# A change to a kernel

A Trainium2 kernel in Tile for eight cores. Each change is traced through the code before it is run; then its result is given, and at the end why.

## The inputs

From the reference program:

~~~python
D_MODEL = 1024
BATCH = 1
SEQ = 256
DEPTH = 2
N_MIXERS = 2
ALPHA = (2 * DEPTH) ** 0.25
BETA = (8 * DEPTH) ** -0.25
LN_EPS = 1e-5
D_FF = 2816
GM_WIDTH = 3 * D_MODEL
GM_CHUNK = 128
GM_GROUPS = 16
GM_GCH = GM_WIDTH // GM_GROUPS
HEAD_DIM = 64
N_HEADS = D_MODEL // HEAD_DIM
N_KV = 4
HPG = N_HEADS // N_KV
CMP_BLOCK = 32
CMP_STRIDE = 16
CMP_HIDDEN = 256
SLC_BLOCK = 64
SLC_TOP = 16
WINDOW = 512
Q_BLOCK = 128
ROPE_THETA = 10000.0
NEG = -1e30
NSA_COLS = N_HEADS * HEAD_DIM + 6 * N_KV * HEAD_DIM + 3 * N_HEADS
kernel_name = 'hybrid_gmlp_nsa_macaron_deepnorm'
_first_inputs = setup_float32
_narrow_inputs = setup_float32
_drawn_inputs = setup_float32
def setup_float32(seed: int = 0) -> dict:
    key = jax.random.key(0)
    kx, k0, k1 = jax.random.split(key, 3)
    out = {'x': jax.random.normal(kx, (BATCH, SEQ, D_MODEL), jnp.float32)}
    out.update(_layer(k0, 'l0_', 0))
    out.update(_layer(k1, 'l1_', 1))
    return out
def setup_float32(seed=0):
    import zlib
    import numpy as np
    out = dict(_first_inputs(seed))
    spreads = {}
    factors = {'l0_ln1_g': 5.372,
     'l0_ln1_b': 5.1,
     'l0_gm_ln_g': 8.0,
     'l0_gm_ln_b': 8.0,
     'l0_ln2_g': 5.856,
     'l0_ln2_b': 5.371,
     'l0_ln3_g': 5.567,
     'l0_ln3_b': 5.403,
     'l1_ln1_g': 5.599,
     'l1_ln1_b': 5.219,
     'l1_nsa_cmp_pe_k': 8.0,
     'l1_nsa_cmp_w1_k': 2.751,
     'l1_nsa_cmp_pe_v': 19.074,
     'l1_ln2_g': 28.674,
     'l1_ln2_b': 27.176,
     'l1_ln3_g': 31.964,
     'l1_ln3_b': 30.361}
    for name, (base, spread) in spreads.items():
        noise = np.random.default_rng([zlib.crc32(name.encode()), seed]).standard_normal(out[name].shape)
        drawn = base * np.exp(spread * noise) if base else spread * noise
        out[name] = __import__('jax').numpy.asarray(drawn.astype(out[name].dtype))
    for name, factor in factors.items():
        out[name] = (out[name] * factor).astype(out[name].dtype)
    return out
def setup_float32(seed=0):
    out = dict(_narrow_inputs(seed))
    wider = {'l1_ln2_g': 4.68, 'l1_ln2_b': 4.68, 'l1_ln3_g': 6.34, 'l1_ln3_b': 6.35}
    for name, times in wider.items():
        mean = out[name].mean()
        out[name] = (mean + times * (out[name] - mean)).astype(out[name].dtype)
    return out
def setup_float32(seed=0):
    import zlib
    import numpy as np
    out = dict(_drawn_inputs(seed))
    spreads = {}
    factors = {}
    for name, (base, spread) in spreads.items():
        noise = np.random.default_rng([zlib.crc32(name.encode()), seed]).standard_normal(out[name].shape)
        drawn = base * np.exp(spread * noise) if base else spread * noise
        out[name] = __import__('jax').numpy.asarray(drawn.astype(out[name].dtype))
    for name, factor in factors.items():
        out[name] = (out[name] * factor).astype(out[name].dtype)
    return out
def setup_inputs():
    return {k: jnp.asarray(v).astype(jnp.bfloat16) for k, v in setup_float32(0).items()}
~~~

## The kernel

This version passes the check below.

~~~python
import math
import ml_dtypes
import numpy as np
import concourse.bass as bass
from concourse import mybir
BF = mybir.dt.bfloat16
FH = mybir.dt.float16
F32 = mybir.dt.float32
ACT = mybir.ActivationFunctionType
ALU = mybir.AluOpType
AX = mybir.AxisListType
ENG = mybir.EngineType
GROUPS = [list(range(8))]
ALPHA = 4.0 ** 0.25
EPS = 1e-5
NSUB = 6
CORES = ("core_a", "core_b", "hbm")
def input_shard_spec():
    spec = {}
    for l in (0, 1):
        for f in (1, 2):
            spec[f"l{l}_ffn{f}_w_out"] = (CORES, None)
    spec["l0_gm_ln_g"] = (CORES,)
    spec["l0_gm_ln_b"] = (CORES,)
    spec["l0_gm_w_s"] = (CORES, None, None)
    spec["l0_gm_b_s"] = (CORES, None)
    spec["l0_gm_w_out"] = (CORES, None)
    spec["l1_nsa_w_out"] = (CORES, None)
    return spec
def _consts():
    p = np.arange(128)
    eye = np.eye(128, dtype=np.float32)
    causal = np.where(p[None, :] <= p[:, None], 0.0, -1e30).astype(np.float32)
    n = np.arange(16)
    cm = []
    for x in (0, 1):
        t = 128 * x + p
        ok = (16 * n + 31)[None, :] <= t[:, None]
        ok &= (n < 15)[None, :]
        cm.append(np.tile(np.where(ok, 0.0, -1e30).astype(np.float32), (1, 2)))
    tril = (p[None, :] <= p[:, None]).astype(np.float32)
    cb = np.concatenate([causal, causal, cm[0], cm[1], tril], axis=1)
    ce = np.concatenate([eye, 0.5 * eye], axis=1)
    bm = ((p[:, None] // 8) == (p[None, :] // 8)).astype(np.float32) / 8.0
    cs = np.concatenate([bm, np.zeros((128, 1)), np.full((128, 1), EPS), np.full((128, 1), -0.5)], axis=1)
    freq = (10000.0 ** (-np.arange(32, dtype=np.float32) / np.float32(32))).astype(np.float32)
    cols = []
    for x in (0, 1):
        ang = (128 * x + p).astype(np.float32)[:, None] * freq[None, :]
        c, s = np.cos(ang), np.sin(ang)
        c64 = np.concatenate([c, c], axis=1)
        s64 = np.concatenate([-s, s], axis=1)
        cols.append(np.concatenate([0.125 * c64, 0.125 * c64, c64, c64], axis=1))
        cols.append(np.concatenate([0.125 * s64, 0.125 * s64, s64, s64], axis=1))
    angc = (16 * n + 31).astype(np.float32)[None, :] * freq[p % 32][:, None]
    cols += [np.cos(angc), np.sin(angc)]
    cols.append((p >= 31).astype(np.float32)[:, None])
    cf = np.concatenate(cols, axis=1).astype(np.float32)
    return ce.astype(ml_dtypes.bfloat16), cb.astype(ml_dtypes.bfloat16), cs.astype(np.float32), cf
NEED = {0: 0, 1: 7, 2: 13, 3: 19, 4: 33, 5: 39}
PACE = {("R", 0, 0): 2, ("R", 0, 1): 2, ("G", 0, 0): 3, ("G", 0, 1): 1}
for _i in (2, 3, 4, 5):
    for _X in (0, 1):
        PACE["R", _i, _X] = 3
FFN_AT = {-1: 1, 2: 1, 3: 1, 7: 1}
AT = {1: {-1: 1, 2: 1, 4: 1, 5: 1}, 2: FFN_AT, 3: FFN_AT, 4: {-1: 1, 0: 1, 1: 1, 2: 1}, 5: FFN_AT}
class Kern:
    def __init__(self, tc, ins, outs):
        self.tc, self.nc, self.ins, self.out = tc, tc.nc, ins, outs[0]
    def mm(self, out, lhsT, rhs, start, stop):
        return self.nc.tensor.matmul(out, lhsT, rhs, start=start, stop=stop)
    def ps(self, shape, dt=F32, tag="mm"):
        return self.psum[tag].tile(shape, dt, name=tag, tag=tag)
    def wk(self, shape, dt, tag):
        pool = self.work1 if tag in ("ra", "rb", "hx", "hq", "pexp", "pb", "pT", "pc", "gsq", "gz", "gwr", "part0", "part1", "gv0", "gv1", "gu0", "gu1") else self.work
        return pool.tile(shape, dt, name=tag, tag=tag)
    def load(self, out, in_):
        d = self.nc.sync.dma_start(out=out, in_=in_)
        if self.gate is not None:
            info = mybir.DependencyInfo(mybir.DependencyClass.Sync, mybir.DependencyReason.DATA)
            self.tc.add_manual_dep(d.ins, self.gate.ins.name, info, reason="paced load")
    def release(self, n, gate):
        self.gate = gate
        for _ in range(min(n, len(self.loads))):
            self.loads.pop(0)()
        self.gate = None
    def ffn_chunks(self, l, f):
        ins, pid = self.ins, self.pid
        src = ins[f"l{l}_ffn{f}_w_in"].rearrange("(a p) f -> p a f", p=128)
        s2 = ins[f"l{l}_ffn{f}_w_out"]
        def win(a, q):
            def go():
                if (a, q) == (0, 0):
                    self.w[f"ffn{l}{f}"] = (self.fw.tile([128, 8, 2, 352], BF, name="wi", tag="wi"),
                                            self.fw.tile([128, 3, 1024], BF, name="wo", tag="wo"))
                wi = self.w[f"ffn{l}{f}"][0]
                self.load(wi[:, a:a + 4, q, :], src[:, a:a + 4, bass.ds(pid * 352 + 2816 * q, 352)])
            return go
        def wo2():
            wo = self.w[f"ffn{l}{f}"][1]
            self.load(wo[:, 0:2, :], s2[0:256, :].rearrange("(a p) f -> p a f", p=128))
            self.load(wo[0:96, 2, :], s2[256:352, :])
        return [win(0, 0), win(0, 1), win(4, 0), win(4, 1), wo2]
    def gm_chunks(self):
        ins, pp, pid = self.ins, self.pers, self.pid
        wv = pp.tile([128, 8, 384], BF, name="gwv")
        wu = pp.tile([128, 8, 384], BF, name="gwu")
        wgo = pp.tile([96, 4, 1024], BF, name="gwo")
        ws = pp.tile([128, 2, 128], BF, name="gws")
        gG = pp.tile([128, 384], BF, name="gG")
        gB = pp.tile([128, 384], BF, name="gB")
        bsr = pp.tile([128, 2, 128], BF, name="bsr")
        self.nc.gpsimd.memset(bsr[:], 0.0)
        src = ins["l0_gm_w_in"].rearrange("(a p) f -> p a f", p=128)
        self.w["gm"] = (wv, wu, wgo, ws, gG, gB, bsr)
        def small():
            self.load(self.cb[:], self.cbd[:, :])
            self.load(ws[:], ins["l0_gm_w_s"].rearrange("g t s -> t g s"))
            self.load(gG[:], ins["l0_gm_ln_g"][:].partition_broadcast(128))
            self.load(gB[:], ins["l0_gm_ln_b"][:].partition_broadcast(128))
            self.load(bsr[0:1, :, :], ins["l0_gm_b_s"][:, :].unsqueeze(0))
        def win(w, a, off):
            return lambda: self.load(w[:, a:a + 4, :], src[:, a:a + 4, bass.ds(pid * 384 + off, 384)])
        return [win(wv, 0, 3072), win(wv, 4, 3072), win(wu, 0, 0), win(wu, 4, 0), small,
                lambda: self.load(wgo[:], ins["l0_gm_w_out"].rearrange("(a p) f -> p a f", p=96))]
    def nsa_chunks(self):
        ins, pp, pid = self.ins, self.pers, self.pid
        wn = pp.tile([128, 8, 648], BF, name="wn")
        src = ins["l1_nsa_w_in"].rearrange("(a p) f -> p a f", p=128)
        grp = pid // 2
        w1 = pp.tile([128, 2, 16, 256], BF, name="w1")
        w2 = pp.tile([128, 2, 2, 64], BF, name="w2")
        pe = pp.tile([16, 2, 128], BF, name="pe")
        wno = pp.tile([128, 1024], BF, name="wno")
        self.w["nsa"] = (wn, w1, w2, pe, wno)
        def q():
            self.load(wn[:, :, 0:128], src[:, :, bass.ds(pid * 128, 128)])
            self.load(wn[:, :, 384:390], src[:, :, bass.ds(pid * 6 + 2560, 6)])
        def kv(j, c0):
            return lambda: self.load(wn[:, :, c0:c0 + 64], src[:, :, bass.ds(grp * 64 + 1024 + 256 * j, 64)])
        def small():
            for k, c in enumerate("kv"):
                self.load(pe[:, k, :], ins[f"l1_nsa_cmp_pe_{c}"].rearrange("(j l) d -> j (l d)", l=2))
                self.load(w2[:, k], ins[f"l1_nsa_cmp_w2_{c}"].rearrange("(b p) d -> p b d", p=128))
        def cw(k, h):
            s1 = ins[f"l1_nsa_cmp_w1_{'kv'[k]}"].rearrange("(j l) d h -> (l d) j h", l=2)
            return lambda: self.load(w1[:, k, h:h + 8, :], s1[:, h:h + 8, :])
        return [small] + [cw(k, h) for k in (0, 1) for h in (0, 8)] + [q] + \
            [kv(j, c0) for j, c0 in ((0, 392), (1, 520), (2, 128), (4, 192), (3, 256), (5, 320))] + \
            [lambda: self.load(self.cf[:], self.cfd[:, :]), lambda: self.load(wno[:], ins["l1_nsa_w_out"][:, :])]
    def lnp_chunk(self, i):
        def go():
            l, k = i // 3, i % 3 + 1
            for j, w in enumerate(("g", "b")):
                src = self.ins[f"l{l}_ln{k}_{w}"].rearrange("(g c) -> g c", c=128)
                src = src.unsqueeze(0).broadcast_to([16, 8, 128])
                self.load(self.lnp[:, 2 * i + j, :], src)
        return go
    def setup(self):
        nc, ins, pp = self.nc, self.ins, self.pers
        self.pid = nc.sync.partition_id()
        self.gate = None
        self.w = {}
        ce_np, cb_np, cs_np, cf_np = _consts()
        ced = nc.inline_tensor(ce_np, name="kce")
        csd = nc.inline_tensor(cs_np, name="kcs")
        self.cbd = nc.inline_tensor(cb_np, name="kcb")
        self.cfd = nc.inline_tensor(cf_np, name="kcf")
        ce = pp.tile([128, ce_np.shape[1]], BF, name="ce")
        cs = pp.tile([128, cs_np.shape[1]], F32, name="cs")
        self.cb = pp.tile([128, cb_np.shape[1]], BF, name="cb")
        self.cf = pp.tile([128, cf_np.shape[1]], F32, name="cf")
        self.lnp = pp.tile([128, 12, 128], BF, name="lnp")
        xt = pp.tile([128, 2, 1024], BF, name="xt")
        xres = pp.tile([128, 2, 128], BF, name="xres")
        x = ins["x"]
        nc.scalar.preload_act_table(ACT.Silu)
        nc.scalar.dma_start(out=ce[:], in_=ced[:, :])
        f01 = self.ffn_chunks(0, 1)
        nc.sync.dma_start(out=xt[:, 0, :], in_=x[0, 0:128, :])
        f01[0]()
        f01[1]()
        nc.sync.dma_start(out=xt[:, 1, :], in_=x[0, 128:256, :])
        f01[2]()
        f01[3]()
        f01[4]()
        for X in (0, 1):
            nc.scalar.dma_start(
                out=xres[:, X, :],
                in_=x[0][bass.ds(nc.scalar.partition_id() * 16 + 128 * X, 16), :].rearrange("t (g c) -> (t g) c", c=128))
        nc.scalar.dma_start(out=cs[:], in_=csd[:, :])
        self.lnp_chunk(0)()
        self.loads = self.gm_chunks()
        self.loads.insert(5, self.lnp_chunk(1))
        f02 = self.ffn_chunks(0, 2)
        self.loads += f02 + [self.lnp_chunk(2)] + self.ffn_chunks(1, 1) + [self.lnp_chunk(3)] + self.nsa_chunks() + \
            [self.lnp_chunk(4)] + self.ffn_chunks(1, 2) + [self.lnp_chunk(5)]
        self.nload = len(self.loads)
        self.ident = ce[:, 0:128]
        self.halfI = ce[:, 128:256]
        self.identh = pp.tile([128, 128], FH, name="identh")
        self.causal2 = self.cb[:, 0:256].rearrange("p (h s) -> p h s", h=2)
        self.cmask = [self.cb[:, 256 + 32 * X:288 + 32 * X].rearrange("p (h n) -> p h n", h=2) for X in (0, 1)]
        self.tril = self.cb[:, 320:448]
        self.bm = cs[:, 0:128]
        self.epsc = cs[:, 128:130]
        self.mhalf = cs[:, 130:131]
        self.cos = [self.cf[:, 512 * X:256 + 512 * X] for X in (0, 1)]
        self.sin = [self.cf[:, 256 + 512 * X:512 + 512 * X] for X in (0, 1)]
        self.cosc = self.cf[:, 1024:1040]
        self.sinc = self.cf[:, 1040:1056]
        self.anym = self.cf[:, 1056:1057]
        warm = pp.tile([128, 512], BF, name="warm")
        nc.vector.memset(warm[:], 0.0)
        self.warm = warm
        self.heat(10)
        nc.vector.tensor_copy(self.identh[:], self.ident)
        self.xt, self.xres = xt, xres
        self.x0T = pp.tile([128, 2, 8, 128], BF, name="x0T")
        self.res = [None, None]
    def heat(self, n):
        wp = self.ps([128, 512])
        for _ in range(n):
            self.mm(wp[:], self.warm[:, 0:128], self.warm[:], True, True)
    def xT0(self, X):
        nc = self.nc
        tp = self.ps([128, 8, 128], BF, "s")
        for g in range(8):
            nc.tensor.transpose(tp[:, g, :], self.xt[:, X, g * 128:(g + 1) * 128], self.ident)
        nc.vector.tensor_copy(self.x0T[:, X, 0:4, :], tp[:, 0:4, :])
        nc.scalar.copy(self.x0T[:, X, 4:8, :], tp[:, 4:8, :])
    def split_residual(self, xf, X):
        nc = self.nc
        hi = self.wk([128, 128], BF, f"rhi{X}")
        lo = self.wk([128, 128], BF, f"rlo{X}")
        nc.scalar.mul(hi[:], xf, ALPHA)
        nc.vector.scalar_tensor_tensor(lo[:], xf, ALPHA, hi[:], ALU.mult, ALU.subtract)
        self.res[X] = (hi, lo)
    def xs(self, i, X, g):
        if i == 0:
            return self.x0T[:, X, g, :]
        if i in (1, 4):
            return self.ag[i - 1][X][:].rearrange("p r (t g) -> p (r t) g", g=8)[:, :, g]
        return self.ag[i - 1][X][:, :, g * 16:(g + 1) * 16]
    def bcast(self, dst, src, **kw):
        sem = self.sems[self.nsem]
        self.nsem += 1
        n = self.cc.remote_dma_broadcast_einops(dst, src, remote_sem=sem, **kw)
        self.cc.wait_inc(sem, n, acquire=[dst])
    def rsdt(self, i):
        return FH if i < 5 else BF
    def rsv(self, i, X):
        ap = self.rs[i][X][:]
        return ap if i < 5 else ap.bitcast(BF)
    def out_proj(self, i, X, terms):
        nc = self.nc
        part = self.wk([128, 1024], self.rsdt(i), f"part{X}")
        o = [self.ps([128, 256]) for _ in range(4)]
        nt = len(terms)
        first = nt - 1 if nt == 3 else nt // 2
        order = [(n, k) for n in (0, 1) for k in range(first)] + [(n, k) for n in (0, 1) for k in range(first, nt)] +             [(n, k) for n in (2, 3) for k in range(nt)]
        for q, (n, k) in enumerate(order):
            l, r = terms[k]
            self.mm(o[n][:], l, r[:, n * 256:(n + 1) * 256], k == 0, k == nt - 1)
            if k == nt - 1:
                c = n * 256
                if n % 2:
                    g = nc.scalar.copy(part[:, c:c + 256], o[n][:])
                else:
                    nc.vector.tensor_copy(part[:, c:c + 256], o[n][:])
            if q % 2 and q < len(order) - 1:
                yield
        self.bcast(self.rsv(i, X), part[:], rearrange="R (S t) (g c) -> S (t g) R c", sizes={"t": 16, "g": 8})
        self.release(PACE.get(("R", i, X), 2), g)
    def hmul(self, h, hT, b):
        nc = self.nc
        m = (128, 128, 96)[b]
        sg = self.wk([128, 128], F32, "sg")
        nc.scalar.activation(sg[0:m], h[0][0:m], ACT.Silu)
        nc.vector.tensor_mul(hT[0:m, b, :], sg[0:m], h[1][0:m])
    def ffn(self, i, X, l, f):
        wi, wo = self.w[f"ffn{l}{f}"]
        hT = self.wk([128, 3, 128], BF, f"hT{X}")
        for b in range(3):
            m = (128, 128, 96)[b]
            h = [self.ps([128, 128]), self.ps([128, 128])]
            for q in range(2):
                for g in range(8):
                    self.mm(h[q][0:m, :], wi[:, g, q, b * 128:b * 128 + m], self.xs(i, X, g), g == 0, g == 7)
                if q == 0:
                    yield
            self.hmul(h, hT, b)
            yield
        terms = [(hT[0:m, b, :], wo[0:m, b, :]) for b, m in enumerate((128, 128, 96))]
        yield from self.out_proj(i, X, terms)
    def ffn0_in(self, X, a):
        wi, _ = self.w["ffn01"]
        if a == 0:
            self.h0 = getattr(self, "h0", {})
            self.h0[X] = [self.ps([128, 2, 128], F32, t) for t in (("mm", "mm", "mm"), ("mm", "mm", "y"))[X]]
        for q in range(2):
            for b in range(3):
                m = (128, 128, 96)[b]
                for g in range(a, a + 4):
                    self.mm(self.h0[X][b][0:m, q, :], wi[:, g, q, b * 128:b * 128 + m], self.xs(0, X, g),
                            g == 0 and q == 0, g == 7 and q == 1)
    def ffn0_out(self, X):
        _, wo = self.w["ffn01"]
        hT = self.wk([128, 3, 128], BF, f"hT{X}")
        for b in range(3):
            self.hmul([self.h0[X][b][:, q, :] for q in (0, 1)], hT, b)
        yield from self.out_proj(0, X, [(hT[0:m, b, :], wo[0:m, b, :]) for b, m in enumerate((128, 128, 96))])
    def gm_pre(self):
        nc = self.nc
        wv, wu, wgo, ws, gG, gB, bsr = self.w["gm"]
        wm = self.pers.tile([128, 2, 128], BF, name="gwm")
        self.gwT = self.pers.tile([128, 2, 128], BF, name="gwT")
        for g in range(2):
            nc.vector.tensor_mul(wm[:, g, :], ws[:, g, :], self.tril)
        tp = self.ps([128, 2, 128], BF, "s")
        for g in range(2):
            nc.tensor.transpose(tp[:, g, :], wm[:, g, :], self.ident)
        nc.vector.tensor_copy(self.gwT[:], tp[:])
        self.one0 = self.pers.tile([128, 96], BF, name="one0")
        nc.gpsimd.memset(self.one0[:], 0.0)
        nc.gpsimd.memset(self.one0[0:1, :], 1.0)
    def gm(self, i, X):
        nc = self.nc
        wv, wu, wgo, ws, gG, gB, bsr = self.w["gm"]
        vp = self.ps([128, 384])
        for g in range(8):
            self.mm(vp[:], self.xs(i, X, g), wv[:, g, :], g == 0, g == 7)
            if g == 3:
                yield
        v = self.wk([128, 384], F32, f"gv{X}")
        st = self.wk([128, 2], F32, f"gst{X}")
        sq = self.wk([128, 384], F32, "gsq")
        nc.scalar.activation(v[:], vp[:], ACT.Gelu_apprx_tanh, accum_out=st[:, 0:1])
        gt = nc.vector.scalar_tensor_tensor(sq[:], v[:], 1.0, v[:], ALU.mult, ALU.mult, accum_out=st[:, 1:2])
        self.bcast(self.gst[X][:], st[:], repeat="R p f -> S p R f")
        self.release(PACE.get(("S", i, X), 1), gt)
        yield
        up = self.ps([96, 4, 128])
        for j in range(4):
            for g in range(8):
                self.mm(up[:, j, :], wu[:, g, j * 96:(j + 1) * 96], self.xs(i, X, g), g == 0, g == 7)
            if j == 2:
                s2 = self.wk([128, 2], F32, "gs2")
                nc.vector.tensor_reduce(s2[:], self.gst[X][:].rearrange("p r k -> p k r"), AX.X, ALU.add)
                mu = self.wk([128, 1], F32, "gmu")
                nc.vector.tensor_scalar(mu[:], s2[:, 0:1], 1.0 / 3072, None, ALU.mult)
                e2 = self.wk([128, 1], F32, "ge2")
                nc.vector.tensor_scalar(e2[:], s2[:, 1:2], 1.0 / 3072, EPS, ALU.mult, ALU.add)
                va = self.wk([128, 1], F32, "gva")
                nc.vector.scalar_tensor_tensor(va[:], mu[:], mu[:, 0:1], e2[:], ALU.mult, ALU.subtract, reverse1=True)
                rs = self.wk([128, 1], F32, "grs")
                nc.gpsimd.tensor_tensor(rs[:], va[:], self.mhalf, ALU.pow)
                nc.vector.scalar_tensor_tensor(v[:], v[:], mu[:, 0:1], gG[:], ALU.subtract, ALU.mult)
                z = self.wk([128, 384], FH, "gz")
                nc.vector.tensor_scalar(z[:], v[:], rs[:, 0:1], None, ALU.mult)
            if j == 0 and X == 0:
                self.gm_pre()
            if j < 3:
                yield
        u = self.wk([96, 4, 128], F32, f"gu{X}")
        nc.scalar.activation(u[:], up[:], ACT.Gelu_apprx_tanh)
        sp = self.ps([96, 4, 128])
        for j in range(4):
            cs = slice(j * 96, (j + 1) * 96)
            self.mm(sp[:, j, :], gB[:, cs], self.gwT[:, j // 2, :], j == 0, False)
            self.mm(sp[:, j, :], self.one0[:], bsr[:, j // 2, :], False, False)
        yield
        for j in range(4):
            cs = slice(j * 96, (j + 1) * 96)
            self.mm(sp[:, j, :], z[:, cs], self.gwT[:, j // 2, :], False, j == 3)
        uv = self.wk([96, 4, 128], BF, f"guv{X}")
        for j in (0, 2):
            nc.vector.tensor_mul(uv[:, j:j + 2, :], sp[:, j:j + 2, :], u[:, j:j + 2, :])
        yield
        yield from self.out_proj(i, X, [(uv[:, j, :], wgo[:, j, :]) for j in range(4)])
    def nsa_pre(self):
        nc, pp = self.nc, self.pers
        wn, w1, w2, pe, wno = self.w["nsa"]
        for c0 in (392, 520):
            nc.gpsimd.tensor_copy(wn[:, :, c0 + 64:c0 + 128], wn[:, :, c0:c0 + 64])
        peT = pp.tile([128, 2, 16], BF, name="peT")
        tp = self.ps([128, 2, 16], BF, "s")
        for k in range(2):
            nc.tensor.transpose(tp[:, k, :], pe[:, k, :], self.ident[0:16, 0:16])
        nc.vector.tensor_copy(peT[:], tp[:])
        bp = self.ps([128, 4], F32, "s")
        for k in range(2):
            for hb in range(2):
                for j in range(16):
                    self.mm(bp[:, 2 * k + hb:2 * k + hb + 1], w1[:, k, j, hb * 128:(hb + 1) * 128],
                            peT[:, k, j:j + 1], j == 0, j == 15)
        self.cbias = pp.tile([128, 4], F32, name="cbias")
        nc.vector.tensor_copy(self.cbias[:], bp[:])
        self.w2kd = pp.tile([128, 2, 2, 64], BF, name="w2kd")
        self.w2kr = pp.tile([128, 2, 2, 64], BF, name="w2kr")
        self.w2v = pp.tile([128, 2, 64], BF, name="w2v")
        nc.gpsimd.tensor_scalar(self.w2v[:], w2[:, 1], 0.5, None, ALU.mult)
        for h in range(2):
            nc.gpsimd.tensor_scalar(self.w2kd[:, :, h, :], w2[:, 0], 0.5, None, ALU.mult)
            nc.gpsimd.tensor_scalar(self.w2kr[:, :, h, 0:32], w2[:, 0, :, 32:64], -0.5, None, ALU.mult)
            nc.gpsimd.tensor_scalar(self.w2kr[:, :, h, 32:64], w2[:, 0, :, 0:32], 0.5, None, ALU.mult)
        def zt(shape, name, dt=BF):
            t = pp.tile(shape, dt, name=name)
            nc.gpsimd.memset(t[:], 0.0)
            return t
        self.KC2 = pp.tile([128, 2, 256], BF, name="KC2")
        self.hk = zt([128, 2, 16], "hk", FH)
        self.hv = zt([128, 2, 2, 32], "hv", FH)
        self.Kc = zt([128, 2, 16], "Kc", FH)
        self.vbd = zt([128, 128], "vbd")
        self.pcm = [zt([128, 128], f"pcm{X}") for X in (0, 1)]
        self.KS = pp.tile([128, 2, 2, 2, 128], FH, name="KS")
        self.VS = zt([128, 2, 2, 2, 128], "VS")
        self.rt = [zt([128, 5, 128], f"rt{X}", FH) for X in (0, 1)]
    def nsa(self, i, X):
        nc = self.nc
        wn, w1, w2, pe, wno = self.w["nsa"]
        pr = self.ps([128, 512])
        for g in range(8):
            self.mm(pr[:, 0:390], self.xs(i, X, g), wn[:, g, 0:390], g == 0, g == 7)
        yield
        kc = self.ps([128, 2, 128])
        for k in range(2):
            for g in range(8):
                self.mm(kc[:, k, :], wn[:, g, 392 + 128 * k:520 + 128 * k], self.xs(i, X, g), g == 0, g == 7)
        rt = self.rt[X]
        ra = self.wk([128, 4, 64], F32, "ra")
        rb = self.wk([128, 4, 64], F32, "rb")
        pv = pr[:, 0:256].rearrange("p (h d) -> p h d", d=64)
        sn = self.sin[X].rearrange("p (h d) -> p h d", d=64)
        nc.vector.tensor_mul(ra[:], pv, self.cos[X].rearrange("p (h d) -> p h d", d=64))
        nc.vector.tensor_mul(rb[:, :, 0:32], pv[:, :, 32:64], sn[:, :, 0:32])
        nc.vector.tensor_mul(rb[:, :, 32:64], pv[:, :, 0:32], sn[:, :, 32:64])
        nc.vector.tensor_add(rt[:, 0, :], ra[:, 0:2, :].rearrange("p h d -> p (h d)"), rb[:, 0:2, :].rearrange("p h d -> p (h d)"))
        rk = rt[:, 1:5, :].rearrange("p (b h) d -> p b h d", h=2)
        for h in range(2):
            nc.vector.tensor_add(rk[:, :, h, 64 * h:64 * h + 64], ra[:, 2:4, :], rb[:, 2:4, :])
        vv = pr[:, 256:384].rearrange("p (b d) -> p b d", d=64)
        for h in range(2):
            nc.scalar.copy(self.VS[:, :, X, h, 64 * h:64 * h + 64], vv)
        sig = self.wk([128, 2, 3], F32, "sig")
        nc.scalar.activation(sig[:], pr[:, 384:390].rearrange("p (h b) -> p h b", b=3), ACT.Tanh, scale=0.5)
        nc.vector.tensor_scalar(sig[:], sig[:], 0.5, 0.5, ALU.mult, ALU.add)
        if X == 0:
            nc.vector.tensor_scalar(sig[:, :, 0], sig[:, :, 0], self.anym, None, ALU.mult)
        nc.scalar.copy(self.KC2[0:64, :, 128 * X:128 * X + 128], kc[0:64])
        if X == 0:
            nc.scalar.copy(self.KC2[64:128, :, 0:127], kc[64:128, :, 1:128])
        else:
            nc.scalar.copy(self.KC2[64:128, :, 127:255], kc[64:128])
        tp = self.ps([128, 5, 128], FH)
        for s in range(5):
            nc.tensor.transpose(tp[:, s, :], rt[:, s, :], self.identh[:])
        qT = self.wk([128, 128], FH, "qT")
        nc.vector.tensor_copy(qT[:], tp[:, 0, :])
        nc.vector.tensor_copy(self.KS[:, 0, X], tp[:, 1:3, :])
        nc.scalar.copy(self.KS[:, 1, X], tp[:, 3:5, :])
        yield
        n0, cnt = ((0, 7), (7, 8))[X]
        hp = self.ps([128, 4, 16])
        for k in range(2):
            for hb in range(2):
                for j in range(16):
                    a = 16 * n0 + 2 * j
                    self.mm(hp[:, 2 * k + hb, 0:cnt], w1[:, k, j, hb * 128:(hb + 1) * 128],
                            self.KC2[:, k, a:a + 16 * (cnt - 1) + 1:16], j == 0, j == 15)
        sc = []
        for b in range(2):
            s = self.ps([128, 2, 256])
            for kb in range(X + 1):
                ks = s[:, :, kb * 128:(kb + 1) * 128]
                self.mm(ks, qT[:], self.KS[:, b, kb], True, kb < X)
                if kb == X:
                    self.mm(ks, self.ident, self.causal2, False, True)
            sc.append(s)
        yield
        nk = 128 * (X + 1)
        hx = self.wk([128, 4, 16], F32, "hx")
        hq = self.wk([128, 4, 16], F32, "hq")
        c4 = (slice(None), slice(None), slice(0, cnt))
        nc.vector.tensor_tensor(hx[c4], hp[c4], self.cbias[:].unsqueeze(2).to_broadcast([128, 4, cnt]), ALU.add)
        nc.vector.tensor_mul(hq[c4], hx[c4], hx[c4])
        nc.vector.tensor_scalar(hq[c4], hq[c4], 0.044715, 1.0, ALU.mult, ALU.add)
        nc.vector.tensor_mul(hq[c4], hq[c4], hx[c4])
        nc.scalar.activation(hq[c4], hq[c4], ACT.Tanh, scale=0.7978845608028654)
        nc.vector.scalar_tensor_tensor(self.hk[:, :, n0:n0 + cnt], hq[:, 0:2, 0:cnt], 1.0, hx[:, 0:2, 0:cnt], ALU.add, ALU.mult)
        for h in range(2):
            nc.vector.scalar_tensor_tensor(self.hv[:, :, h, n0:n0 + cnt], hq[:, 2:4, 0:cnt], 1.0, hx[:, 2:4, 0:cnt], ALU.add, ALU.mult)
        nm = self.wk([128, 3, 2], F32, "nm")
        sm = self.wk([128, 2, 3], F32, "sm")
        pe_ = self.wk([128, 2, 2, 256], F32, "pexp")
        for b in range(2):
            nc.vector.tensor_reduce(nm[:, 1 + b, :], sc[b][:, :, 0:nk], AX.X, ALU.max, negate=True)
            for h in range(2):
                nc.scalar.activation(pe_[:, b, h, 0:nk], sc[b][:, h, 0:nk], ACT.Exp, bias=nm[:, 1 + b, h:h + 1],
                                     accum_out=sm[:, h, 1 + b:2 + b])
        ck = self.ps([128, 2, 16])
        for q, wq in enumerate((self.w2kd, self.w2kr)):
            for hb in range(2):
                self.mm(ck[:, q, :], wq[:, hb].rearrange("p h d -> p (h d)"), self.hk[:, hb, :], hb == 0, hb == 1)
        cv = self.ps([64, 64])
        for hb in range(2):
            self.mm(cv[:], self.hv[:, hb].rearrange("p h n -> p (h n)"), self.w2v[:, hb, :], hb == 0, hb == 1)
        k1 = self.wk([128, 16], F32, "k1")
        k2 = self.wk([128, 16], F32, "k2")
        nc.vector.tensor_mul(k1[:], ck[:, 0, :], self.cosc)
        nc.vector.tensor_mul(k2[:], ck[:, 1, :], self.sinc)
        for h in range(2):
            hs = slice(64 * h, 64 * h + 64)
            nc.vector.tensor_add(self.Kc[hs, h, :], k1[hs], k2[hs])
            nc.scalar.copy(self.vbd[32 * h:32 * h + 32, 64 * h:64 * h + 64], cv[32 * h:32 * h + 32, :])
        scc = self.ps([128, 2, 16])
        self.mm(scc[:], qT[:], self.Kc[:], True, False)
        self.mm(scc[:], self.ident, self.cmask[X], False, True)
        yield
        nc.vector.tensor_reduce(nm[:, 0, :], scc[:], AX.X, ALU.max, negate=True)
        pc = self.wk([128, 2, 16], F32, "pc")
        for h in range(2):
            nc.scalar.activation(pc[:, h, :], scc[:, h, :], ACT.Exp, bias=nm[:, 0, h:h + 1], accum_out=sm[:, h, 0:1])
        r = self.wk([128, 2, 3], F32, "rr")
        nc.vector.reciprocal(r[:], sm[:])
        nc.vector.tensor_mul(r[:], r[:], sig[:])
        pb = self.wk([128, 2, 2, 256], BF, "pb")
        for b in range(2):
            for h in range(2):
                nc.vector.tensor_scalar(pb[:, b, h, 0:nk], pe_[:, b, h, 0:nk], r[:, h, 1 + b:2 + b], None, ALU.mult)
        for h in range(2):
            nc.vector.tensor_scalar(self.pcm[X][:, 32 * h:32 * h + 16], pc[:, h, :], r[:, h, 0:1], None, ALU.mult)
        tiles = [(b, h, kb) for b in range(2) for h in range(2) for kb in range(X + 1)]
        t1 = self.ps([128, len(tiles), 128], BF)
        t2 = self.ps([128, 128], BF, "s")
        for k, (b, h, kb) in enumerate(tiles):
            nc.tensor.transpose(t1[:, k, :], pb[:, b, h, kb * 128:(kb + 1) * 128], self.ident)
        nc.tensor.transpose(t2[:], self.pcm[X][:], self.ident)
        pT = self.wk([128, 9, 128], BF, "pT")
        half = len(tiles) // 2
        nc.vector.tensor_copy(pT[:, 0:half, :], t1[:, 0:half, :])
        nc.scalar.copy(pT[:, half:2 * half, :], t1[:, half:2 * half, :])
        nc.vector.tensor_copy(pT[:, 8, :], t2[:])
        yield
        op = self.ps([128, 128])
        for k, (b, h, kb) in enumerate(tiles):
            self.mm(op[:], self.VS[:, b, kb, h, :], pT[:, k, :], k == 0, False)
        self.mm(op[:], self.vbd[:], pT[:, 8, :], False, True)
        oT = self.wk([128, 128], BF, "oT")
        nc.vector.tensor_copy(oT[:], op[:])
        yield
        yield from self.out_proj(i, X, [(oT[:], wno[:])])
    def ln(self, i, X, last):
        nc = self.nc
        y = self.ps([128, 128], F32, "y")
        hi, lo = self.res[X]
        self.mm(y[:], self.ident, hi[:], True, False)
        self.mm(y[:], self.ident, lo[:], False, False)
        yield
        lam = self.ident if i in (1, 4) else self.halfI
        rs = self.rsv(i, X)
        for r in range(8):
            self.mm(y[:], lam, rs[:, r, :], False, r == 7)
        bst = self.wk([128, 6], F32, "bst")
        sums = self.wk([128, 2], F32, "sums")
        nc.vector.bn_stats(bst[:], y[:])
        nc.vector.bn_aggr(sums[:], bst[:])
        nc.vector.scalar_tensor_tensor(sums[:, 1:2], sums[:, 0:1], sums[:, 0:1], sums[:, 1:2], ALU.mult, ALU.add)
        st = self.ps([128, 2], F32, "s")
        self.mm(st[:], self.bm, self.epsc, True, False)
        yield
        self.mm(st[:], self.bm, sums[:], False, True)
        mu = self.wk([128, 1], F32, "mu")
        nc.vector.tensor_copy(mu[:], st[:, 0:1])
        va = self.wk([128, 1], F32, "va")
        nc.vector.scalar_tensor_tensor(va[:], mu[:], mu[:, 0:1], st[:, 1:2], ALU.mult, ALU.subtract, reverse1=True)
        rstd = self.wk([128, 1], F32, "rstd")
        nc.gpsimd.tensor_tensor(rstd[:], va[:], self.mhalf, ALU.pow)
        z = self.wk([128, 128], F32, "z")
        nc.vector.scalar_tensor_tensor(z[:], y[:], st[:, 0:1], self.lnp[:, 2 * i, :], ALU.subtract, ALU.mult)
        xb = self.wk([128, 128], BF if last else FH, "xbl" if last else "xb")
        nc.vector.scalar_tensor_tensor(xb[:], z[:], rstd[:, 0:1], self.lnp[:, 2 * i + 1, :], ALU.mult, ALU.add)
        yield
        if last:
            self.bcast(self.fin[X][:], xb[:], repeat="R p f -> S p R f")
            dst = self.out[0, X * 128:(X + 1) * 128, :].rearrange("(r t) (g c) -> (t g) r c", t=16, c=128)
            nc.sync.dma_start(out=dst, in_=self.fin[X][:])
            return
        tp = self.ps([128, 128], FH, "s")
        nc.tensor.transpose(tp[:], xb[:], self.identh[:])
        xo = self.wk([128, 128], FH, f"xo{X}")
        if i in (0, 3):
            gt = nc.vector.tensor_copy(xo[:], tp[:])
        else:
            gt = nc.vector.tensor_copy(xo[:].rearrange("c (g t) -> c g t", g=8), tp[:].rearrange("c (t g) -> c g t", g=8))
        self.bcast(self.ag[i][X][:], xo[:], repeat="R p f -> S p R f")
        self.release(PACE.get(("G", i, X), 1), gt)
        yield
        xf = self.wk([128, 128], F32, "xf")
        nc.vector.scalar_tensor_tensor(xf[:], z[:], rstd[:, 0:1], self.lnp[:, 2 * i + 1, :], ALU.mult, ALU.add)
        self.split_residual(xf[:], X)
        yield
    def stage(self, i, X):
        if X == 0:
            self.release(NEED[i] - (self.nload - len(self.loads)), None)
        if i == 1:
            return self.gm(i, X)
        if i == 4:
            return self.nsa(i, X)
        return self.ffn(i, X, i // 3, 1 + (i % 3) // 2)
    def run(self):
        nc = self.nc
        def weave(main, side, at):
            for k in [-1] + list(range(99)):
                if k >= 0 and next(main, 0) == 0:
                    break
                for _ in range(at.get(k, 0)):
                    next(side, None)
            for _ in side:
                pass
        last = NSUB - 1
        self.xT0(0)
        self.ffn0_in(0, 0)
        self.xT0(1)
        self.ffn0_in(1, 0)
        self.ffn0_in(0, 4)
        weave(self.ffn0_out(0), iter(()), {})
        self.ffn0_in(1, 4)
        for X in (0, 1):
            self.split_residual(self.xres[:, X, :], X)
        weave(self.ffn0_out(1), iter(()), {})
        pre = {1: self.gm_pre, 3: self.nsa_pre}
        table = {0: ACT.Gelu_apprx_tanh, 1: ACT.Silu, 3: ACT.Exp, 4: ACT.Silu}
        carry = self.ln(0, 0, last == 0)
        next(carry)
        next(carry)
        if 0 < last:
            nc.scalar.preload_act_table(table[0])
        self.heat(8)
        next(carry)
        self.heat(6)
        next(carry)
        self.heat(8)
        for _ in carry:
            pass
        for i in range(1, NSUB):
            at = AT[i]
            weave(self.stage(i, 0), self.ln(i - 1, 1, False), at)
            weave(self.stage(i, 1), self.ln(i, 0, i == last), at)
            if i in table and i < last:
                nc.scalar.preload_act_table(table[i])
            if i == 3 and last > 3:
                self.nsa_pre()
        for _ in self.ln(last, 1, True):
            pass
    def go(self):
        tc, nc = self.tc, self.nc
        with tc.sbuf_pool(name="pers", bufs=1) as self.pers, tc.sbuf_pool(name="work", bufs=2) as self.work, \
                tc.sbuf_pool(name="fw", bufs=3) as self.fw, tc.sbuf_pool(name="work1", bufs=1) as self.work1, \
                tc.psum_pool(name="pmm", bufs=5) as pmm, tc.psum_pool(name="py", bufs=1) as py, \
                tc.psum_pool(name="psm", bufs=2) as psm:
            self.psum = {"mm": pmm, "y": py, "s": psm}
            pp = self.pers
            two = [[pp.tile([128, 8, 128], FH, name=f"rs{i}{X}") for X in (0, 1)] for i in range(2)]
            self.rs = [two[i % 2] for i in range(NSUB)]
            twog = [[pp.tile([128, 8, 128], FH, name=f"ag{i}{X}") for X in (0, 1)] for i in range(2)]
            self.ag = [twog[i % 2] for i in range(NSUB - 1)]
            self.fin = [pp.tile([128, 8, 128], BF, name=f"fin{X}") for X in (0, 1)]
            self.gst = [pp.tile([128, 8, 2], F32, name=f"gstr{X}") for X in (0, 1)]
            shared = [t[:] for row in two + twog for t in row] + [t[:] for t in self.fin]
            n = 4 * NSUB
            if NSUB > 1:
                shared += [t[:] for t in self.gst]
                n += 2
            with tc.collective(replica_groups=GROUPS, shared_outs=shared, sems=n) as self.cc:
                self.sems, self.nsem = self.cc.sems, 0
                with tc.manual_schedule(engines={ENG.PE, ENG.Activation, ENG.DVE, ENG.Pool, ENG.SP}):
                    self.setup()
                    self.run()
def kernel(tc, ins, outs):
    Kern(tc, ins, outs).go()
~~~

## The check

Each version is built for the chip and then run in the instruction-level simulator with its race detector on. The run must end, and the outputs must be finite and agree with the reference within bounds. A version can fail by a data race, a semaphore race, a deadlock, NaN or inf, wrong values, a read of memory that it has not written, or a refusal by the build. The simulator fills memory that was never written with NaN and refuses most reads of bytes that still belong to an earlier tile. Tile gives a tile its slot at its first write; tiles of one tag take their slots in the order in which the code first writes them, while other ready work may be reordered; a deadlock over slots is found when the kernel is built.

## Change 1, to the kernel above

~~~diff
--- before.py
+++ after.py
@@ -41,8 +41,8 @@
     tril = (p[None, :] <= p[:, None]).astype(np.float32)
     cb = np.concatenate([causal, causal, cm[0], cm[1], tril], axis=1)
     ce = np.concatenate([eye, 0.5 * eye], axis=1)
-    bm = ((p[:, None] // 8) == (p[None, :] // 8)).astype(np.float32) / 8.0
-    cs = np.concatenate([bm, np.zeros((128, 1)), np.full((128, 1), EPS), np.full((128, 1), -0.5)], axis=1)
+    bm = ((p[:, None] // 8) == (p[None, :] // 8)).astype(np.float32) * 4.0
+    cs = np.concatenate([bm, np.zeros((128, 1)), np.full((128, 1), 128.0 * EPS), np.full((128, 1), -0.5)], axis=1)
     freq = (10000.0 ** (-np.arange(32, dtype=np.float32) / np.float32(32))).astype(np.float32)
     cols = []
     for x in (0, 1):
@@ -57,12 +57,13 @@
     cols.append((p >= 31).astype(np.float32)[:, None])
     cf = np.concatenate(cols, axis=1).astype(np.float32)
     return ce.astype(ml_dtypes.bfloat16), cb.astype(ml_dtypes.bfloat16), cs.astype(np.float32), cf
-NEED = {0: 0, 1: 7, 2: 13, 3: 19, 4: 33, 5: 39}
+NEED = {0: 0, 1: 7, 2: 13, 3: 19, 4: 34, 5: 40}
 PACE = {("R", 0, 0): 2, ("R", 0, 1): 2, ("G", 0, 0): 3, ("G", 0, 1): 1}
-for _i in (2, 3, 4, 5):
+for _i in (1, 2, 3, 4, 5):
     for _X in (0, 1):
-        PACE["R", _i, _X] = 3
-FFN_AT = {-1: 1, 2: 1, 3: 1, 7: 1}
+        PACE["R", _i, _X] = (0, 3, 4, 4, 3, 3)[_i]
+        PACE["G", _i, _X] = (0, 0, 1, 1, 0, 0)[_i]
+FFN_AT = {-1: 1, 3: 1, 6: 1, 12: 1}
 AT = {1: {-1: 1, 2: 1, 4: 1, 5: 1}, 2: FFN_AT, 3: FFN_AT, 4: {-1: 1, 0: 1, 1: 1, 2: 1}, 5: FFN_AT}
 class Kern:
     def __init__(self, tc, ins, outs):
@@ -218,6 +219,7 @@
         self.xt, self.xres = xt, xres
         self.x0T = pp.tile([128, 2, 8, 128], BF, name="x0T")
         self.res = [None, None]
+        self.lnG = [None, None]
     def heat(self, n):
         wp = self.ps([128, 512])
         for _ in range(n):
@@ -258,7 +260,9 @@
         o = [self.ps([128, 256]) for _ in range(4)]
         nt = len(terms)
         first = nt - 1 if nt == 3 else nt // 2
-        order = [(n, k) for n in (0, 1) for k in range(first)] + [(n, k) for n in (0, 1) for k in range(first, nt)] +             [(n, k) for n in (2, 3) for k in range(nt)]
+        e = 3 if nt == 3 else 2
+        order = [(n, k) for n in range(e) for k in range(first)] + [(n, k) for n in range(e) for k in range(first, nt)]
+        order += [(n, k) for n in range(e, 4) for k in range(nt)]
         for q, (n, k) in enumerate(order):
             l, r = terms[k]
             self.mm(o[n][:], l, r[:, n * 256:(n + 1) * 256], k == 0, k == nt - 1)
@@ -287,8 +291,8 @@
             for q in range(2):
                 for g in range(8):
                     self.mm(h[q][0:m, :], wi[:, g, q, b * 128:b * 128 + m], self.xs(i, X, g), g == 0, g == 7)
-                if q == 0:
-                    yield
+                    if g == 3 or (g == 7 and q == 0):
+                        yield
             self.hmul(h, hT, b)
             yield
         terms = [(hT[0:m, b, :], wo[0:m, b, :]) for b, m in enumerate((128, 128, 96))]
@@ -555,6 +559,8 @@
         nc = self.nc
         y = self.ps([128, 128], F32, "y")
         hi, lo = self.res[X]
+        self.lnG[X] = self.wk([128, 128], BF, f"lnG{X}")
+        nc.gpsimd.tensor_scalar(self.lnG[X][:], self.lnp[:, 2 * i, :], 64.0, 0.0, ALU.mult, ALU.add)
         self.mm(y[:], self.ident, hi[:], True, False)
         self.mm(y[:], self.ident, lo[:], False, False)
         yield
@@ -563,22 +569,26 @@
         for r in range(8):
             self.mm(y[:], lam, rs[:, r, :], False, r == 7)
         bst = self.wk([128, 6], F32, "bst")
-        sums = self.wk([128, 2], F32, "sums")
+        sq = self.wk([128, 2], F32, "sq")
         nc.vector.bn_stats(bst[:], y[:])
-        nc.vector.bn_aggr(sums[:], bst[:])
-        nc.vector.scalar_tensor_tensor(sums[:, 1:2], sums[:, 0:1], sums[:, 0:1], sums[:, 1:2], ALU.mult, ALU.add)
+        nc.vector.scalar_tensor_tensor(sq[:], bst[:, 1::3], 64.0, bst[:, 1::3], ALU.mult, ALU.mult)
         st = self.ps([128, 2], F32, "s")
         self.mm(st[:], self.bm, self.epsc, True, False)
         yield
-        self.mm(st[:], self.bm, sums[:], False, True)
-        mu = self.wk([128, 1], F32, "mu")
-        nc.vector.tensor_copy(mu[:], st[:, 0:1])
+        self.mm(st[:], self.bm, bst[:, 1:3], False, False)
+        self.mm(st[:], self.bm, bst[:, 4:6], False, False)
+        for q in (0, 1):
+            self.mm(st[:, 1:2], self.bm, sq[:, q:q + 1], False, q == 1)
         va = self.wk([128, 1], F32, "va")
-        nc.vector.scalar_tensor_tensor(va[:], mu[:], mu[:, 0:1], st[:, 1:2], ALU.mult, ALU.subtract, reverse1=True)
+        m64 = self.wk([128, 1], F32, "m64")
+        nc.vector.tensor_copy(m64[:], st[:, 0:1])
+        nc.vector.scalar_tensor_tensor(va[:], m64[:], m64[:, 0:1], st[:, 1:2], ALU.mult, ALU.subtract, reverse1=True)
         rstd = self.wk([128, 1], F32, "rstd")
         nc.gpsimd.tensor_tensor(rstd[:], va[:], self.mhalf, ALU.pow)
+        mu = self.wk([128, 1], F32, "mu")
+        nc.vector.tensor_scalar(mu[:], m64[:], 1.0 / 64, None, ALU.mult)
         z = self.wk([128, 128], F32, "z")
-        nc.vector.scalar_tensor_tensor(z[:], y[:], st[:, 0:1], self.lnp[:, 2 * i, :], ALU.subtract, ALU.mult)
+        nc.vector.scalar_tensor_tensor(z[:], y[:], mu[:, 0:1], self.lnG[X][:], ALU.subtract, ALU.mult)
         xb = self.wk([128, 128], BF if last else FH, "xbl" if last else "xb")
         nc.vector.scalar_tensor_tensor(xb[:], z[:], rstd[:, 0:1], self.lnp[:, 2 * i + 1, :], ALU.mult, ALU.add)
         yield
@@ -595,7 +605,7 @@
         else:
             gt = nc.vector.tensor_copy(xo[:].rearrange("c (g t) -> c g t", g=8), tp[:].rearrange("c (t g) -> c g t", g=8))
         self.bcast(self.ag[i][X][:], xo[:], repeat="R p f -> S p R f")
-        self.release(PACE.get(("G", i, X), 1), gt)
+        self.release(PACE.get(("G", i, X), 0), gt)
         yield
         xf = self.wk([128, 128], F32, "xf")
         nc.vector.scalar_tensor_tensor(xf[:], z[:], rstd[:, 0:1], self.lnp[:, 2 * i + 1, :], ALU.mult, ALU.add)
@@ -651,6 +661,7 @@
             if i in table and i < last:
                 nc.scalar.preload_act_table(table[i])
             if i == 3 and last > 3:
+                self.release(NEED[4] - (self.nload - len(self.loads)), None)
                 self.nsa_pre()
         for _ in self.ln(last, 1, True):
             pass
~~~

### Trace

1. Hunks, in order.
 - `_consts`: `bm` becomes 4.0 on each 8-partition block; the second column of `epsc` becomes 128·EPS.
 - `NEED`, `PACE`, `FFN_AT`: when loads are traced and where `ln` is woven into `ffn`.
 - `setup`: `self.lnG`, a list of two.
 - `out_proj`: for three terms, `o[0..2]` open together, then `o[3]` (tag "mm", 5 banks).
 - `ffn`: extra yields.
 - `ln`: tile `lnG{X}` from `lnp` on Pool; statistics without `bn_aggr`; new tags `sq`, `m64`; four matmuls into `st`; `z` uses `mu` and `lnG`.
 - `release` after the gather: default 0. `run`: a release before `nsa_pre`.

2. Scaling of `st`. Partitions are (t, g), so one token is 8 partitions of 128 channels. The `epsc` matmul gives column 0 = 0 and column 1 = 8·4·128·EPS = 4096·EPS. The constants block is still 128 + 1 + 1 + 1 = 131 columns, so `cs[:, 128:130]` and `cs[:, 130:131]` still name epsilon and −0.5.

3. Does `bst` hold what is assumed? Six values per partition fit two triples (count, mean, count·variance), 64 elements each; the Trainium skill does not give this layout. With it, `bst[:, 1:3]` and `bst[:, 4:6]` are (mean, M2) of each half. Column 0 of `st` is 4·Σ₈(mₑ+mₒ) = 4·16·mean = 64·mean. `sq` is 64·m² at columns 1 and 4 (`1::3` of six gives exactly two). Column 1 is 4096·EPS + 4·Σ(M2 + 64·m²) = 4·1024·E[y²] + 4096·EPS. The factors 4, 64 and 128 are consistent only with M2 as count times variance, which is the form a count-weighted aggregate takes.

4. Normalisation. `va` with `reverse1=True` is column 1 − m64² = 4096·(var + EPS), so `rstd` = 1/(64σ). `mu` = m64/64. `z` = (y − mu)·64·gain, and `z·rstd + bias` is the plain result. `xf` uses the same `z` and `rstd`, so the residual agrees. `lnG` in bf16 is the gain times a power of two, hence exact.

5. Accumulation group in `st`. The `epsc` matmul has start True and writes both columns; the following four have start False. Their bits are set, so all add, the one-column `st[:, 1:2]` included. Is column 0 left open because stop comes only on column 1? Stop has no effect on the hardware: the Trainium skill's PSUM page states that `last_mm` behaves as 0x0. In `gm`, `sp` likewise sets stop on its j == 3 columns only and is then read whole. Another `first_mm` in the bank is excluded, since `st` has its own "s" slot.

6. Operands. `sq` reads `bst` twice in SBUF, at the same start quadrant. `va` has one PSUM tensor input, `st[:, 1:2]`; the z line has one, `y`. `lnG` on Pool reads and writes SBUF only. fp32 matmul operands starting at column 1 or 4 are 4-byte aligned.

7. `lnG` reads `lnp[:, 2 * i, :]` at the start of `ln`, much earlier than before. Is that row's load already traced? Load list: gm 6 plus lnp1 inserted at index 5, giving 0–6; f02 at 7–11; lnp2 at 12; f11 at 13–17; lnp3 at 18; nsa 14 entries at 19–32; lnp4 at 33; f12 at 34–38; lnp5 at 39; total 40. `stage(i, 0)` runs its release when called, before the weave advances any generator. NEED 7, 13, 19, 34, 40 cover indices 5, 12, 18, 33, 39. With 33, lnp4 would not have been guaranteed; 34 includes it. lnp0 is loaded in `setup`. Every `lnG` read follows its write in the trace.

8. `nsa_pre` reads `wn`, `pe`, `w1`, `w2` (indices 19–30) after i == 3. The added `self.release(NEED[4] - ...)` brings the count to at least 34 first. If it is already larger, the negative range does nothing.

9. Pacing. A gate is `g` or `gt`, both traced earlier, so an SP wait points backwards. Could a load overwrite weights in use? Only `wi`/`wo` rotate, with 3 slots: f12 takes ffn01's slot, whose readers end in stage 0, before index 34 can be released. `release(0, gt)` pops nothing.

10. `out_proj` slots. In `ffn`, with two banks held by the b = 2 pair, o0, o1 and o2 take three: 5 of 5. o3 needs `hmul` of b = 2, which depends on no later PE work. In `ffn0_out(0)` all five are held at the start: three by X = 0, two by X = 1, the latter closed only by `ffn0_in(1, 4)`, which PE runs later. o0, o1, o2 take the X = 0 banks as `hmul` frees them. o3 then waits for one of o0..o2; the order finishes (0,2), (1,2), (2,2) before (3,0), and the copies are traced with them. No cycle. First writes come in order 0, 1, 2, 3. The last `g` is the n = 3 copy. For four terms and one term the order equals the old.

11. Weave. `ffn` now yields 4 times per b, 12 in all, then 5 in `out_proj`. `ln` segments run at −1, 3, 6 and 12, the rest after main. Segment 3 broadcasts at k = 12, inside `out_proj` and before its own broadcast, as at the old k = 7. Semaphores total 12 + 10 + 2 + 2 = 26, equal to n. Reuse of `rs` and `ag` rests on the same data chain, which the shift leaves alone.

12. Slots in `ln`. `y` has one bank, read last by `z`; the next `ln` starts after the side generator is drained. `st` loses its last reader at `va`, sooner than before. `lnG0`, `lnG1`, `mu`, `m64` each have two slots. SBUF grows by about 1.1 KiB; the pools come to roughly 195 KiB of 208.

13. Weighing. No fault is found. The riskiest access is the early `lnp` read by `lnG`, closed by `NEED` 34 and 40 with the release in `stage`. The riskiest value is the `bst` layout, on which the scale factors agree. The forecast is a pass.

Verdict before the run: it passes the check (chance of passing: 88 in 100).

### Result

The version passed the check.

## Why change 1 passed

A near version read memory that it had not written, or went out of bounds:

~~~text
concourse.bass_interp.WorkerFailure: Worker process crashed during simulation: 1 (exit code 1), 2 (exit code 1), 3 (exit code 1), 4 (exit code 1), 5 (exit code 1), 6 (exit code 1), 7 (exit code 1), 8 (exit code 1)
Worker 1 raised RuntimeError: Attempt to read data for sbuf tensor wn_170 (id: 34) accessed memory that's uninitialized
(The other workers' errors are in this exception's `raised`, and on stderr.)
~~~

From that version to this one:

~~~diff
--- before.py
+++ after.py
@@ -58,9 +58,10 @@
     cf = np.concatenate(cols, axis=1).astype(np.float32)
     return ce.astype(ml_dtypes.bfloat16), cb.astype(ml_dtypes.bfloat16), cs.astype(np.float32), cf
-NEED = {0: 0, 1: 7, 2: 13, 3: 19, 4: 33, 5: 39}
+NEED = {0: 0, 1: 7, 2: 13, 3: 19, 4: 34, 5: 40}
 PACE = {("R", 0, 0): 2, ("R", 0, 1): 2, ("G", 0, 0): 3, ("G", 0, 1): 1}
-for _i in (2, 3, 4, 5):
+for _i in (1, 2, 3, 4, 5):
     for _X in (0, 1):
-        PACE["R", _i, _X] = 3
+        PACE["R", _i, _X] = (0, 3, 4, 4, 3, 3)[_i]
+        PACE["G", _i, _X] = (0, 0, 1, 1, 0, 0)[_i]
 FFN_AT = {-1: 1, 3: 1, 6: 1, 12: 1}
 AT = {1: {-1: 1, 2: 1, 4: 1, 5: 1}, 2: FFN_AT, 3: FFN_AT, 4: {-1: 1, 0: 1, 1: 1, 2: 1}, 5: FFN_AT}
@@ -661,4 +662,5 @@
                 nc.scalar.preload_act_table(table[i])
             if i == 3 and last > 3:
+                self.release(NEED[4] - (self.nload - len(self.loads)), None)
                 self.nsa_pre()
         for _ in self.ln(last, 1, True):
~~~

The place most easily broken is the copy in `nsa_pre`, `nc.gpsimd.tensor_copy(wn[:, :, c0 + 64:c0 + 128], wn[:, :, c0:c0 + 64])`. Its sources at columns 392 and 520 are loads 25 and 26 of `self.loads`, so 27 loads must be issued first.

Change 1 lowers the gather default to 0. In the near version the releases before `nsa_pre` then sum to 4 (R0) + 3 + 1 (G0) + 2 (S) + 4 (R1) + 6 (R2) + 6 (R3) = 26. Load 25 is issued and load 26, `kv(1, 520)`, is not. The second copy reads unwritten `wn`, which fits the message; it names `wn_170` but no columns. They follow from the count: the other reads of `wn`, in `nsa`, come after `stage(4, 0)` has brought the count to 33.

Here the releases give 10 for R0, G0 and S (S by its default of 1), then 6 (R1), 8 + 2 (R2, G2), 8 (R3) and 1 (`G, 3, 0`): 35. That already covers 27. The added `self.release(NEED[4] - ...)` therefore pops nothing; it guarantees 34 whatever the pacing. Each alone should suffice (not run).

The earlier passing kernel had 31, through its gather default of 1. The rule comes from the code and the message: a load still in `self.loads` has written nothing.

On a chip. No chip run of this version is shown, and a pass in the simulator leaves that open.

The trace in hindsight. The forecast was right. Step 8 decided it: it places the release before the reads of `wn`, and allows a negative range. It leaves the count unmade; it is 35, so the range is -1.

Step 7 is false in "With 33, lnp4 would not have been guaranteed". `ln(4, 0)` starts after `out_proj(4, 0)` has released 3 more, so 33 gives at least 36, and `lnp4` is index 33. Step 13 repeats this by closing the early `lnp` read with `NEED` 34 and 40.

Step 12's 195 KiB is an estimate, and step 3's `bst` layout an assumption; the pass settles that layout for the simulator.

To carry over. When a change lowers a default that paces queued loads, sum the releases up to the first read of what each load writes (one buffer, like `wn`, can be filled by several loads), helpers called between stages included, and compare with that load's index plus one.
